# A change to a kernel

A Trainium2 kernel in raw Bass. Each change is traced through the code before it is run; then its result is given, and at the end why.

## The inputs

From the reference program:

~~~python
D_MODEL = 1024
BATCH = 1
SEQ = 256
DEPTH = 2
GRID_W = 64
CTX_LEN = 256
ROPE_BASE = 10000.0
NORM_EPS = 1e-6
LB_FLOOR = 1e-30
Q_BLOCK = 128
CHUNK = 64
GLA_HEADS = 4
GLA_DK = 32
GLA_DV = 64
GLA_GATE_RANK = 16
GLA_GATE_NORM = 16.0
HG_HEADS = 4
HG_DIM = 64
MLA_HEADS = 4
MLA_Q_RANK = 192
MLA_KV_RANK = 128
MLA_NOPE = 64
MLA_ROPE = 32
MLA_DV = 64
DIFF_HEADS = 4
DIFF_DQK = 32
DIFF_DV = 64
PEER_HEADS = 8
PEER_NKEYS = 128
PEER_N_EXPERTS = PEER_NKEYS * PEER_NKEYS
PEER_DQ = 256
PEER_TOPK = 16
TOKEN_BLOCK = 128
GLA_COLS = (GLA_HEADS * GLA_DK, GLA_HEADS * GLA_DK, GLA_HEADS * GLA_DV, GLA_HEADS * GLA_DV, GLA_GATE_RANK, GLA_GATE_RANK)
HG_COLS = (HG_HEADS * HG_DIM,) * 5
MLA_COLS = (MLA_Q_RANK, MLA_KV_RANK, MLA_ROPE)
DIFF_COLS = (DIFF_HEADS * 2 * DIFF_DQK, DIFF_HEADS * 2 * DIFF_DQK, DIFF_HEADS * DIFF_DV)
MIXER_COLS = (sum(GLA_COLS), sum(HG_COLS), sum(MLA_COLS), sum(DIFF_COLS))
IN_COLS = sum(MIXER_COLS)
~~~

The reference program's inputs, by name, type and shape:

~~~text
x: float32 [1, 256, 1024]
c: float32 [1, 1024]
ctx: float32 [1, 256, 1024]
c_ctx: float32 [1024]
ada_w: float32 [2, 1024, 6144]
ada_b: float32 [2, 6144]
norm_mix_g: float32 [2, 1024]
norm_ffn_g: float32 [2, 1024]
w_in: float32 [2, 1024, 3200]
w_out: float32 [2, 1024, 1024]
gla_gate_w: float32 [2, 2, 16, 128]
gla_gate_b: float32 [2, 2, 128]
gla_norm_g: float32 [2, 64]
hgrn_lb_raw: float32 [2, 256]
hgrn_norm_g: float32 [2, 64]
mla_q_norm_g: float32 [2, 192]
mla_kv_norm_g: float32 [2, 128]
mla_w_uq: float32 [2, 192, 384]
mla_w_ukv: float32 [2, 128, 512]
diff_lambda: float32 [2, 4, 32]
diff_norm_g: float32 [2, 64]
peer_wq: float32 [2, 1024, 2048]
peer_keys: float32 [2, 8, 2, 128, 128]
peer_u: float32 [2, 16384, 1024]
peer_v: float32 [2, 16384, 1024]
final_norm_g: float32 [1024]
~~~

## The kernel

This version passes the check below. Parts that the changes do not touch are left out, as marked.

~~~python
from contextlib import ExitStack
import math
import numpy as np
import concourse.bass as bass
from concourse import mybir
F32 = mybir.dt.float32
F32R = mybir.dt.float32r
U32 = mybir.dt.uint32
I32 = mybir.dt.int32
ALU = mybir.AluOpType
ACT = mybir.ActivationFunctionType
AX = mybir.AxisListType.X
P = 128
# ... lines 14 to 16 left out
DC = D_MODEL // P
CTX = 256
SEQ = 256
T = CTX + SEQ
TT = T // P
DEPTH = 2
# ... lines 23 to 25 left out
GLA_GATE_NORM = 16.0
HG_CHUNKS = 2
LB_FLOOR = 1e-30
DV = 64
HEADS = 4
MLA_Q, MLA_KV, MLA_NOPE, MLA_ROPE = 192, 128, 64, 32
MLA_DQ = MLA_NOPE + MLA_ROPE
DIFF_DQK = 32
# ... lines 34 to 36 left out
HZ = 8
CQ0, CQ1, CKV = 12, 13, 14
DQ, DK = 15, 17
FM = 19
SILU_CHUNKS = 6
TMC = 3 * HEADS * DV
KR0, GZ0 = 64, 96
LEVELS = [64, 32, 16, 8, 4, 2, 1]
NL = len(LEVELS)
HALF = P // 2
# ... lines 47 to 51 left out
PH = 8
NKEY = 128
TOPK = 16
# ... lines 55 to 57 left out
SMALL = 2.0 ** -40
UP = 2.0 ** 60
class Chain:
    def __init__(self, sem):
        self.sem, self.n = sem, 0
# ... lines 63 to 68 left out
def f32(ap):
    return ap.bitcast(F32)
def product(nc, out, w, x, start, stop):
    nc.tensor.matmul(out, w[0], x[0], start=start, stop=False)
    nc.tensor.matmul(out, w[0], x[1], start=False, stop=False)
    return nc.tensor.matmul(out, w[1], x[0], start=False, stop=stop)
def bc(ap, axis, n):
    ap = ap.unsqueeze(axis)
    shape = list(ap.shape)
    shape[axis] = n
    return ap.to_broadcast(shape)
# ... lines 80 to 84 left out
def build(nc, d, out):
    ctx = ExitStack()
    layer_sems = []
    def sem(name):
        layer_sems.append(nc.alloc_semaphore(name=name))
        return layer_sems[-1]
# ... lines 91 to 94 left out
    def sb(st, name, shape, dt=F32):
        return st.enter_context(nc.sbuf_tensor(name, shape, dt))
    with ctx:
        ps = ctx.enter_context(nc.psum_tensor("ps", [P, 8, BANK], F32))
        xT = sb(ctx, "xT", [P, DC, T])
        mods = [sb(ctx, f"mod{l}", [P, 6 * DC, 2]) for l in range(DEPTH)]
        ident = sb(ctx, "ident", [P, P])
        ones = sb(ctx, "ones", [P, P])
# ... lines 103 to 111 left out
        cvec = sb(ctx, "cvec", [P, DC, 2])
        silu_c = sb(ctx, "silu_c", [P, DC, 2])
        sel = sb(ctx, "sel", [P, 2])
        onecol = sb(ctx, "onecol", [P, 1])
        epscol = sb(ctx, "epscol", [P, 1])
        dve_chain = Chain(ctx.enter_context(nc.semaphore("dve_chain")))
        ada_slab_in = [ctx.enter_context(nc.semaphore(f"ada_slab_in{r}")) for r in range(2)]
        ada_bias_in, ada_zeroed, ada_row_mm, ada_row_ev, ada_col_mm = (
            ctx.enter_context(nc.semaphore(f"ada_{x}")) for x in ("bias_in", "zeroed", "row_mm", "row_ev", "col_mm"))
        ada_before = [0, 0]
# ... lines 122 to 127 stand in the diff
                tag = f"ada{l}_{first}"
                self.slab = sb(st, f"{tag}_slab", [P, 2, DC, BANK])
                self.bias = sb(st, f"{tag}_bias", [P, 4 * n])
                self.row = sb(st, f"{tag}_row", [P, 2, BANK])
            def load(self, sp, i):
                c = self.first + i
                if i == 0:
                    sp.dma_start(self.bias[:], d["ada_b"][self.l, :, 4 * c:4 * (c + self.n)]).then_inc(ada_bias_in, 16)
                if i >= 2:
                    sp.wait_ge(ada_row_mm, self.chunks0 + i - 1)
# ... lines 138 to 151 stand in the diff
                        mm = nc.tensor.matmul(ps[32 * q:32 * q + 2, self.banks[i % 2], :], silu_c[:, k, :], self.slab[:, i % 2, k, :],
                                              start=(half == 0), stop=(half == 1))
                mm.then_inc(ada_row_mm, 1)
                if i:
                    self.columns(pe, i - 1)
            def columns(self, pe, i):
                pe.wait_ge(ada_row_ev, self.chunks0 + i + 1)
                for j in range(4):
                    o = 2 * (4 * i + j)
                    mm = nc.tensor.matmul(ps[:, self.banks[2], o:o + 2], self.row[:, i % 2, j * P:(j + 1) * P], sel[:],
                                          start=True, stop=True)
                mm.then_inc(ada_col_mm, 1)
            def evac(self, act, i):
                act.wait_ge(ada_row_mm, self.chunks0 + i + 1)
                if i >= 2:
                    act.wait_ge(ada_col_mm, self.chunks0 + i - 1)
                nc.scalar.activation(self.row[:, i % 2, :], ps[:, self.banks[i % 2], :], ACT.Copy).then_inc(ada_row_ev, 1)
            def add_bias(self, dve):
                dve.wait_ge(ada_bias_in, 16 * (self.part + 1))
                dve.wait_ge(ada_col_mm, self.chunks0 + self.n)
                got = ps[:, self.banks[2], 0:8 * self.n].rearrange("p (n v) -> p n v", v=2)
                nc.vector.tensor_tensor(mods[self.l][:, 4 * self.first:4 * (self.first + self.n)], got, bc(self.bias[:], 2, 2), ALU.add)
        def phase_start(l, first, n):
            loaded = sem("consts_loaded")
            c_in = sem("c_in")
            sel_in = sem("sel_in")
            c_done = sem("c_done")
            const = [(xT, d["xT"]), (ident, d["ident"]), (mean64, d["mean64"]), (rotp, d["rotp"]),
                     (cosT, d["cosT"]), (sinT, d["sinT"]), (mask, d["mask"]), (maskd, d["maskd"]), (iota, d["iota"])]
            with ExitStack() as st:
# ... lines 182 to 197 left out
                    def _(pe):
                        pe.wait_ge(c_done, 1)
                        pe.wait_ge(sel_in, 16)
                        for i in range(n):
                            ada.rows(pe, i)
                        ada.columns(pe, n - 1)
                    @block.scalar
                    def _(act):
                        act.wait_ge(c_in, 16)
                        nc.scalar.activation(silu_c[:], cvec[:], ACT.Silu).then_inc(c_done, 1)
                        for i in range(n):
                            ada.evac(act, i)
                    @block.vector
                    def _(dve):
                        ada.clear(dve)
                        nc.vector.memset(ones[:], 1.0)
                        nc.vector.memset(meanD[:], 1.0 / D_MODEL)
                        nc.vector.memset(onecol[:], 1.0)
                        nc.vector.memset(epscol[:], EPS)
                        ada.add_bias(dve)
        def phase_norm(name, gain, mod, which, lo, dst, parts=None, turned=None):
# ... lines 219 to 223 left out
            with ExitStack() as st:
# ... lines 225 to 227 left out
                with nc.Block() as block:
                    @block.sync
                    def _(sp):
                        sp.dma_start(g[:], gain).then_inc(g_in, 16)
# ... lines 232 to 293 left out
                    def _(pool):
                        if which is None:
                            return
                        for k in range(0, DC, 2):
# ... lines 298 to 311 stand in the diff
                wl = sb(st, f"proj_wl{l}", [P, 2, DC, P], F32R)
# ... lines 313 to 341 stand in the diff
                                cols = slice((n % 2) * TMC // 2, (n % 2 + 1) * TMC // 2)
                                t = slice((n // 2) * P, (n // 2 + 1) * P)
                                mm = product(nc, ps[:, n, 0:TMC // 2], (hp[0][:, k, t], hp[1][:, k, t]),
# ... lines 345 to 347 left out
                            if k < DC - 1:
# ... lines 349 to 492 stand in the diff
            xj = range(1 if t0 else 0, 2)
# ... lines 494 to 496 left out
            zeroed, tot_done, pool_arg, pool_q, x_ready = (
                sem(f"scan_{x}{l}") for x in ("zeroed", "tot_done", "pool_arg", "pool_q", "x_ready"))
            heads = [(0, GLA_DK * h, GLA_DK) for h in range(4)] + [(1 + h // 2, 64 * (h % 2), 64) for h in range(4)]
            first = [0, 2, 3, 4]
            RB = 6
            EN = 2 * (NU + 2)
            with ExitStack() as st:
# ... lines 504 to 539 left out
                with nc.Block() as block:
# ... lines 541 to 553 left out
                    def _(dve):
# ... lines 555 to 584 left out
                        def gather(pr):
                            for u, unit in enumerate(UNITS):
                                for m in range(2):
# ... lines 588 to 600 left out
                                    for j, (dr, i) in enumerate(unit):
                                        L = LEVELS[i]
# ... lines 603 to 683 left out
                    def _(pe):
# ... lines 685 to 744 left out
                        def output(pr):
# ... lines 746 to 749 left out
                            for t in range(t0, TT):
# ... lines 751 to 758 left out
                                for j, (s, part, o) in enumerate(parts):
                                    for m in range(2):
                                        h = 2 * pr + m
                                        sco = sc[:, h % 4, t, :] if part is None else joined(h % 4, part)[:, o:o + P]
                                        mm = nc.tensor.matmul(ps[64 * m:64 * m + 64, 6 + pr % 2, t * P:(t + 1) * P],
                                                              tm[:, s, h * DV:(h + 1) * DV], sco,
                                                              start=(j == 0), stop=(j == len(parts) - 1))
                            mm.then_inc(o_mm, 1)
                        for pr in range(4):
                            scores(pr)
# ... lines 769 to 775 stand in the diff
            (loaded, sq_done, sum_done, n_done, qk_mm, qk_ev, rot_mm, rot_ev, prep_done, lam_e, lam_x, s_done, nm_done, exp_done,
             diag_done, t_done, ptc_done, pv_done, oev_done, root_done) = (
                sem(f"attn_{x}{l}") for x in ("loaded", "sq_done", "sum_done", "n_done", "qk_mm", "qk_ev", "rot_mm", "rot_ev",
# ... lines 779 to 784 left out
            with ExitStack() as st:
# ... lines 786 to 802 left out
                mx = sb(st, f"smax{l}", [P, c0[-1]])
# ... lines 804 to 809 stand in the diff
                with nc.Block() as block:
                    @block.sync
                    def _(sp):
                        sp.dma_start(wq[:, 0], d["w_uq"][l, 0:P]).then_inc(loaded, 16)
                        sp.dma_start(wq[0:64, 1], d["w_uq"][l, P:MLA_Q]).then_inc(loaded, 16)
                        sp.dma_start(wkv[:], d["w_ukv"][l]).then_inc(loaded, 16)
                        sp.dma_start(gq[:, 0:1], d["g_q0"][l]).then_inc(loaded, 16)
# ... lines 817 to 822 stand in the diff
                        nc.scalar.activation(sq[0:64, 1, lo:], fm[0:64, CQ1, lo:], ACT.Square)
                        nc.scalar.activation(sq[:, 2], fm[:, CKV, :], ACT.Square).then_inc(sq_done, 1)
                        act.wait_ge(lam_e, 1)
                        nc.scalar.activation(lame[:], lame[:], ACT.Exp).then_inc(lam_x, 1)
                        act.wait_ge(sum_done, 1)
                        for j, (width, a) in enumerate(((MLA_Q, lo), (MLA_KV, 0))):
                            nc.scalar.activation(rs[:, j, a:], ps[:, j, a:], ACT.Sqrt, scale=1.0 / width,
                                                 bias=epscol[:]).then_inc(root_done, 1)
# ... lines 831 to 839 left out
                        def exps(n):
                            for c in range(ncomp[n]):
# ... lines 842 to 846 left out
                                scale = (MLA_DQ if n < HEADS * nt else DIFF_DQK) ** -0.5
                                nc.scalar.activation(pr[:, n % 2, c, 0:ns], ps[:, 2 * (n % 2) + c, 0:ns], ACT.Exp, scale=scale,
                                                     bias=nm[:, j:j + 1], accum_out=rsum[:, j:j + 1]).then_inc(exp_done, 1)
# ... lines 850 to 855 left out
                        def evac(h):
                            act.wait_ge(pv_done, nt * (h + 1))
                            p0 = 64 * (h % 2)
                            nc.scalar.activation(mix[p0:p0 + 64, 4 + h // 2, lo:], ps[p0:p0 + 64, 6 + h % 2, lo:], ACT.Copy).then_inc(oev_done, 1)
                        exps(0)
                        exps(1)
                        for n in range(NUN):
                            turned(n)
                            if n + 2 < NUN:
# ... lines 865 to 870 stand in the diff
                        pe.wait_ge(sq_done, 1)
                        nc.tensor.matmul(ps[:, 0, lo:], ones[:], sq[:, 0, lo:], start=True, stop=False)
                        nc.tensor.matmul(ps[:, 0, lo:], ones[0:64, :], sq[0:64, 1, lo:], start=False, stop=True)
                        nc.tensor.matmul(ps[:, 1, :], ones[:], sq[:, 2], start=True, stop=True).then_inc(sum_done, 1)
# ... lines 875 to 890 left out
                        for n, (rows, x) in enumerate(rots):
                            if n == 5:
                                pe.wait_ge(qk_ev, HEADS)
                            if n >= 2:
                                pe.wait_ge(rot_ev, n - 1)
                            nc.tensor.matmul(ps[rows, 4 + n % 2, 0:SEQ], rotp[rows, rows], x, start=True, stop=True).then_inc(rot_mm, 1)
                        pe.wait_ge(prep_done, 1)
                        pe.wait_ge(qk_ev, 3 * HEADS)
                        def scores(n):
                            h, t = n // nt, t0 + n % nt
                            ns = T if t >= 2 else CTX
                            for c in range(ncomp[n]):
                                if n >= 2:
                                    pe.wait_ge(exp_done, c0[n - 1])
                                if h < HEADS:
# ... lines 906 to 935 left out
                        for n in range(NUN):
                            turn(n)
                            if n + 2 < NUN:
# ... lines 939 to 944 stand in the diff
                        def step(ins):
                            dve_chain(dve, ins)
                        dve.wait_ge(loaded, 7 * 16)
                        step(nc.vector.tensor_tensor(lamp[:], lamr[:, 0:4:2], lamr[:, 1:4:2], ALU.mult))
                        nc.vector.tensor_reduce(lame[:], lamp[:], AX, ALU.add).then_inc(lam_e, 1)
# ... lines 950 to 970 left out
                        def maxima(n):
                            ns = keys_of[n]
                            scale = (MLA_DQ if n < HEADS * nt else DIFF_DQK) ** -0.5
# ... lines 974 to 978 left out
                        def diagonals(n):
                            for c in range(ncomp[n]):
# ... lines 981 to 986 left out
                                    nc.vector.tensor_scalar(dg[:, n % 2, c], ident[:], rinv[:, j:j + 1], None, ALU.mult).then_inc(diag_done, 1)
# ... lines 988 to 997 stand in the diff
                                maxima(n + 2)
        def phase_post(l, lo, fm, mix, ada_part):
            lam_init = 0.8 - 0.6 * math.exp(-0.3 * l)
            chunks = [0, 1, 2, 3, 6, 7]
            loaded, sq_done, sum_done, root_done = (sem(f"post_{x}{l}") for x in ("loaded", "sq_done", "sum_done", "root_done"))
# ... lines 1003 to 1008 left out
                    def _(sp):
                        sp.dma_start(g[:], d["g_head"][l]).then_inc(loaded, 16)
                        if ada:
                            for i in range(ada.n):
                                ada.load(sp, i)
# ... lines 1014 to 1035 left out
                        def step(ins):
                            dve_chain(dve, ins)
# ... lines 1038 to 1051 left out
        def add_gated(l, k, which, src, lo, hi=T):
# ... lines 1053 to 1073 left out
                    def _(sp):
                        for c in range(DC):
                            if c >= RW:
                                sp.wait_ge(lo_done, c - RW + 1)
                            sp.dma_start(slab[:, c % RW], d["w_out"][l, c]).then_inc(w_in[c % RW], 16)
# ... lines 1079 to 1100 left out
                    def _(pool):
                        for c in range(DC):
                            pool.wait_ge(hi_done, c + 1)
                            nc.gpsimd.tensor_tensor(wl[:, c % 2], slab[:, c % RW], f32(wh[:, c % 2]), ALU.subtract).then_inc(lo_done, 1)
                    @block.vector
                    def _(dve):
                        for k in range(DC):
                            dve.wait_ge(xhi_done, k + 1)
                            nc.vector.tensor_tensor(xl[:, k, :], mix[:, k, lo:], f32(xh[:, k, :]), ALU.subtract).then_inc(xlo_done, 1)
                        for c in range(DC):
                            dve.wait_ge(mm_done, c + 1)
                            add_gated(l, c, 2, ps[:, c % 4, :], lo).then_inc(ev_done, 1)
        def phase_route(l, lo, hp, ada_part, sparse, eid, eidT, gate, iT=None, jT=None, gT=None):
# ... lines 1114 to 1234 left out
                    def _(pool):
                        for c in range(HP):
                            pool.wait_ge(hi_done, c + 1)
                            nc.gpsimd.tensor_tensor(wl[:, c % 2], slab[:, c % RW], f32(wh[:, c % 2]), ALU.subtract).then_inc(lo_done, 1)
                    @block.vector
                    def _(dve):
                        def step(ins):
                            dve_chain(dve, ins)
# ... lines 1243 to 1397 left out
        def phase_stream(l, lo, hp, hT):
# ... lines 1399 to 1402 left out
            NS = PH * TOPK
            R = 18
            AHEAD = 32
# ... lines 1406 to 1459 left out
                    def _(sp):
                        for c in range(HP):
                            if c >= RW:
                                sp.wait_ge(lo_done, c - RW + 1)
                            sp.dma_start(slab[:, c % RW], d["w_pq"][l, c]).then_inc(w_in[c % RW], 16)
                            if c == 0:
                                sp.dma_start(kT[:], d["keysT"][l]).then_inc(k_in, 16)
# ... lines 1467 to 1583 left out
                        def evac(t):
                            act.wait_ge(quad_mm, 32 * (t + 1))
                            for half in range(2):
                                nc.scalar.activation(hT[:, t, half * BANK:(half + 1) * BANK], ps[:, 6 + half, :],
                                                     ACT.Copy).then_inc(acc_ev, 1)
# ... lines 1589 to 1596 left out
                        def step(ins):
                            dve_chain(dve, ins)
# ... lines 1599 to 1688 left out
        def phase_mixed(l, hp, hT, eid, eidT, gate):
# ... lines 1690 to 1692 left out
            NS = PH * TOPK
# ... lines 1694 to 1942 left out
        for l in range(DEPTH):
            last_layer = l == DEPTH - 1
            lo = CTX if last_layer else 0
            with ExitStack() as st:
                mix = sb(st, f"mix{l}", [P, DC, T])
                with ExitStack() as st1:
# ... lines 1949 to 1963 stand in the diff
                nt = 2
                own = [sb(st, f"h2_{x}{l}", [P, DC, T - CTX], F32R) for x in ("hi", "lo")]
                hT = sb(st, f"hT{l}", [P, nt, D_MODEL])
                if last_layer:
                    hp = [(CTX, T, *own)]
# ... lines 1969 to 1973 left out
                else:
                    eid, eidT = (sb(st, f"{x}{l}", [P, nt, PH * TOPK], U32) for x in ("eid", "eidT"))
                    gate = sb(st, f"gate{l}", [P, nt, PH * TOPK])
                    with ExitStack() as st1:
                        iT, jT, gT = (sb(st1, f"{x}T{l}", [P, T - CTX]) for x in "ijg")
                        with ExitStack() as st2:
                            hp = [(0, CTX, *(sb(st2, f"h2c_{x}{l}", [P, DC, CTX], F32R) for x in ("hi", "lo"))), (CTX, T, *own)]
# ... lines 1981 to 1994 left out
                def _(sp):
                    sp.dma_start(out, y[:, :, CTX:T]).then_inc(stored, 16)
                    sp.wait_ge(stored, 16)
# ... lines 1998 to 2077 left out
~~~

## The check

Each version is built for the chip and then run in the instruction-level simulator with its race detector on. The run must end, and the outputs must be finite and agree with the reference within bounds. A version can fail by a data race, a semaphore race, a deadlock, NaN or inf, wrong values, a read of memory that it has not written, or a refusal by the build. The simulator fills memory that was never written with NaN and refuses most reads of bytes that still belong to an earlier tile.

## Change 1, to the kernel above

~~~diff
--- before.py
+++ after.py
@@ -122,6 +122,7 @@
         class AdaPart:
             def __init__(self, st, l, first, n, banks):
                 self.l, self.first, self.n, self.banks = l, first, n, banks
+                self.single = banks[0] == banks[1]
                 self.chunks0, self.part = ada_before
                 ada_before[0] += n
                 ada_before[1] += 1
@@ -138,14 +139,16 @@
                 src = d["ada_w"][self.l, :, c * BANK:(c + 1) * BANK].rearrange("(k p) n -> p k n", p=P)
                 sp.dma_start(self.slab[:, i % 2], src).then_inc(ada_slab_in[i % 2], 16)
             def clear(self, dve):
-                for r in range(2):
-                    nc.vector.memset(ps[:, self.banks[r], :], 0.0).then_inc(ada_zeroed, 1)
+                for r in range(1 if self.single else 2):
+                    zeroed = nc.vector.memset(ps[:, self.banks[r], :], 0.0)
+                zeroed.then_inc(ada_zeroed, 1)
             def rows(self, pe, i):
                 pe.wait_ge(ada_slab_in[i % 2], 16 * ((self.chunks0 + i) // 2 + 1))
-                if i < 2:
-                    pe.wait_ge(ada_zeroed, 2 * self.part + i + 1)
+                ahead = 1 if self.single else 2
+                if i < ahead:
+                    pe.wait_ge(ada_zeroed, self.part + 1)
                 else:
-                    pe.wait_ge(ada_row_ev, self.chunks0 + i - 1)
+                    pe.wait_ge(ada_row_ev, self.chunks0 + i + 1 - ahead)
                 for half in range(2):
                     for q in range(4):
                         k = 4 * half + q
@@ -298,14 +301,18 @@
                             pool.wait_ge(hi_done, k + 1)
                             for a, b, hi, low in parts:
                                 nc.gpsimd.tensor_tensor(low[:, k, :], dst[:, k, a:b], f32(hi[:, k, :]), ALU.subtract)
-        def phase_proj(l, lo, hp, fm, tm):
-            RW = 4
+        def phase_proj(l, lo, hp, fm, tm, hk, cum, mix):
+            RW = 3
             NT = 2 * TT
+            order = [HZ, HZ + 1, HZ + 2, HZ + 3, CQ1] + [c for c in range(FM) if c not in (HZ, HZ + 1, HZ + 2, HZ + 3, CQ1)]
             w_in = [sem(f"proj_w_in{l}_{r}") for r in range(RW)]
             t_in = [sem(f"projt_w_in{l}_{r}") for r in range(2)]
             hi_done, lo_done, mm_done, ev_done, thi_done, tlo_done, tmm_done, tend = (
                 sem(f"proj_{x}{l}") for x in ("hi", "lo", "mm", "ev", "thi", "tlo", "tmm", "tend"))
+            loaded, z_done, z_read, e_ready, e_done, f_ready, l_done = (
+                sem(f"gates_{x}{l}") for x in ("loaded", "z_done", "z_read", "e_ready", "e_done", "f_ready", "l_done"))
             own = [lo if c in (0, 1, 2, 3, HQ, HQ + 1, GQ, CQ0, DQ, DQ + 1) else 0 for c in range(FM)]
+            Z_AT, GATE_AT = 6, 5
             with ExitStack() as st:
                 slab = sb(st, f"proj_slab{l}", [P, RW, DC, P])
                 wh = sb(st, f"proj_wh{l}", [P, 2, DC, P], F32R)
@@ -313,29 +320,50 @@
                 tslab = sb(st, f"proj_tslab{l}", [P, 2, TMC])
                 th = sb(st, f"proj_th{l}", [P, 2, TMC], F32R)
                 tl = sb(st, f"proj_tl{l}", [P, 2, TMC], F32R)
+                lg = sb(st, f"lg{l}", [P, 6, T])
+                e, r = mix[:, 0:4, :], mix[:, 4:8, :]
+                spare = tm.rearrange("p a n -> p (a n)").rearrange("p (a n) -> p a n", n=T)
+                m, ea = spare[:, 0:4, :], spare[:, 4:6, :]
+                a = sb(st, f"gate_a{l}", [P, 2, T])
+                wg = sb(st, f"gate_w{l}", [P, 2, P])
+                bg = sb(st, f"gate_b{l}", [P, 2])
+                lbr = sb(st, f"lb_raw{l}", [P, DEPTH, HG_CHUNKS])
+                lbe = sb(st, f"lb_exp{l}", [P, DEPTH, HG_CHUNKS])
+                lbs = sb(st, f"lb_sum{l}", [P, 4, HG_CHUNKS])
                 with nc.Block() as block:
                     @block.sync
                     def _(sp):
-                        for c in range(FM):
-                            if c >= RW:
-                                sp.wait_ge(lo_done, c - RW + 1)
-                            sp.dma_start(slab[:, c % RW], d["w_fm"][l, c]).then_inc(w_in[c % RW], 16)
+                        for p, c in enumerate(order):
+                            if p >= RW:
+                                sp.wait_ge(lo_done, p - RW + 1)
+                            sp.dma_start(slab[:, p % RW], d["w_fm"][l, c]).then_inc(w_in[p % RW], 16)
+                            if p == RW - 1:
+                                sp.dma_start(wg[GZ0:P], d["gate_w"][l]).then_inc(loaded, 16)
+                                sp.dma_start(bg[:], d["gate_b"][l]).then_inc(loaded, 16)
+                                sp.dma_start(lbr[:], d["lb_raw"]).then_inc(loaded, 16)
                         for k in range(DC):
                             if k >= 2:
                                 sp.wait_ge(tlo_done, k - 1)
                             sp.dma_start(tslab[:, k % 2], d["w_tm"][l, :, k, :]).then_inc(t_in[k % 2], 16)
                     @block.tensor
                     def _(pe):
-                        for c in range(FM):
-                            pe.wait_ge(lo_done, c + 1)
-                            if c >= 4:
-                                pe.wait_ge(ev_done, c - 3)
-                            a = own[c]
+                        for p, c in enumerate(order):
+                            pe.wait_ge(lo_done, p + 1)
+                            if p >= 4:
+                                pe.wait_ge(ev_done, p - 3)
+                            x = own[c]
                             for k in range(DC):
-                                mm = product(nc, ps[:, c % 4, 0:T - a], (wh[:, c % 2, k, :], wl[:, c % 2, k, :]),
-                                             (hp[0][:, k, a:T], hp[1][:, k, a:T]), k == 0, k == DC - 1)
+                                mm = product(nc, ps[:, p % 4, 0:T - x], (wh[:, p % 2, k, :], wl[:, p % 2, k, :]),
+                                             (hp[0][:, k, x:T], hp[1][:, k, x:T]), k == 0, k == DC - 1)
                             mm.then_inc(mm_done, 1)
+                            if p == Z_AT:
+                                pe.wait_ge(loaded, 48)
+                                pe.wait_ge(ev_done, order.index(CQ1) + 1)
+                                for k in range(2):
+                                    nc.tensor.matmul(ps[:, 4 + k, :], wg[GZ0:P, k, :], fm[GZ0:P, CQ1, :],
+                                                     start=True, stop=True).then_inc(z_done, 1)
                         pe.wait_ge(ev_done, FM)
+                        pe.wait_ge(z_read, 1)
                         for k in range(DC):
                             pe.wait_ge(tlo_done, k + 1)
                             for n in range(NT):
@@ -349,144 +377,125 @@
                                 mm.then_inc(tmm_done, 1)
                     @block.scalar
                     def _(act):
-                        def evac(c):
-                            act.wait_ge(mm_done, c + 1)
-                            a = own[c]
-                            nc.scalar.activation(fm[:, c, a:T], ps[:, c % 4, 0:T - a], ACT.Silu if c < SILU_CHUNKS else ACT.Copy,
+                        def evac(p):
+                            act.wait_ge(mm_done, p + 1)
+                            c = order[p]
+                            x = own[c]
+                            nc.scalar.activation(fm[:, c, x:T], ps[:, p % 4, 0:T - x], ACT.Silu if c < SILU_CHUNKS else ACT.Copy,
                                                  scale=GLA_DK ** -0.5 if c == GQ else 1.0).then_inc(ev_done, 1)
-                        for c in range(FM):
-                            act.wait_ge(w_in[c % RW], 16 * (c // RW + 1))
-                            if c >= 2:
-                                act.wait_ge(mm_done, c - 1)
-                            nc.scalar.activation(wh[:, c % 2], slab[:, c % RW], ACT.Copy).then_inc(hi_done, 1)
-                            if c:
-                                evac(c - 1)
+                        for p in range(FM):
+                            act.wait_ge(w_in[p % RW], 16 * (p // RW + 1))
+                            if p >= 2:
+                                act.wait_ge(mm_done, p - 1)
+                            nc.scalar.activation(wh[:, p % 2], slab[:, p % RW], ACT.Copy).then_inc(hi_done, 1)
+                            if p:
+                                evac(p - 1)
+                            if p == GATE_AT + 2:
+                                act.wait_ge(e_ready, 1)
+                                nc.scalar.activation(lbe[:], lbe[:], ACT.Exp).then_inc(e_done, 1)
+                                act.wait_ge(e_ready, 2)
+                                nc.scalar.activation(e, e, ACT.Exp).then_inc(e_done, 1)
+                            if p == GATE_AT + 4:
+                                act.wait_ge(e_ready, 3)
+                                nc.scalar.activation(ea, ea, ACT.Exp).then_inc(e_done, 1)
+                                act.wait_ge(e_done, 3)
+                                nc.scalar.activation(ea, ea, ACT.Ln, bias=onecol[:], scale=1.0).then_inc(l_done, 1)
                         evac(FM - 1)
                         for k in range(DC):
                             act.wait_ge(t_in[k % 2], 16 * (k // 2 + 1))
                             if k >= 2:
                                 act.wait_ge(tmm_done, k - 1)
                             nc.scalar.activation(th[:, k % 2], tslab[:, k % 2], ACT.Copy).then_inc(thi_done, 1)
+                            if k == 1:
+                                act.wait_ge(f_ready, 1)
+                                nc.scalar.activation(r, r, ACT.Ln).then_inc(l_done, 1)
                     @block.vector
                     def _(dve):
-                        for c in range(FM):
-                            dve.wait_ge(hi_done, c + 1)
-                            nc.vector.tensor_tensor(wl[:, c % 2], slab[:, c % RW], f32(wh[:, c % 2]), ALU.subtract).then_inc(lo_done, 1)
+                        def step(ins):
+                            dve_chain(dve, ins)
+                        def gates():
+                            dve.wait_ge(loaded, 48)
+                            step(nc.vector.tensor_tensor(lbs[:, 0], lbr[:, 0], lbr[:, 1], ALU.max))
+                            nc.vector.tensor_tensor(lbe[:], lbr[:], bc(lbs[:, 0], 1, DEPTH), ALU.subtract).then_inc(e_ready, 1)
+                            dve.wait_ge(ev_done, 4)
+                            nc.vector.tensor_scalar(e, fm[:, HZ:HZ + 4, :], -1.0, 80.0, ALU.mult, ALU.min).then_inc(e_ready, 1)
+                            yield
+                            for k in range(2):
+                                dve.wait_ge(z_done, k + 1)
+                                step(nc.vector.tensor_scalar(a[:, k], ps[:, 4 + k, :], bg[:, k:k + 1], None, ALU.add))
+                            yield
+                            nc.vector.scalar_tensor_tensor(out=ea, in0=a[:], scalar=-1.0, in1=a[:],
+                                                           op0=ALU.mult, op1=ALU.min).then_inc(e_ready, 1)
+                            yield
+                            dve.wait_ge(e_done, 1)
+                            step(nc.vector.tensor_tensor(lbs[:, 0], lbe[:, 0], lbe[:, 1], ALU.add))
+                            step(nc.vector.reciprocal(lbs[:, 1], lbs[:, 0]))
+                            step(nc.vector.tensor_tensor(lbe[:], lbe[:], bc(lbs[:, 1], 1, DEPTH), ALU.mult))
+                            nc.vector.tensor_copy(lbs[:, 0], lbe[:, 0]).then_inc(z_read, 1)
+                            for i in range(1, l + 1):
+                                dve.wait_ge(z_read, 1)
+                                step(nc.vector.tensor_tensor(lbs[:, 0], lbs[:, 0], lbe[:, i], ALU.add))
+                            dve.wait_ge(z_read, 1)
+                            step(nc.vector.tensor_tensor(lbs[:, 1], lbs[:, 0], lbe[:, 0], ALU.subtract))
+                            step(nc.vector.tensor_scalar(lbs[:, 2], lbs[:, 1], -1.0, 1.0, ALU.mult, ALU.add))
+                            step(nc.vector.tensor_scalar(lbs[:, 3], lbs[:, 1], LB_FLOOR, None, ALU.max))
+                            yield
+                            dve.wait_ge(e_done, 2)
+                            step(nc.vector.tensor_scalar(r, e, 1.0, None, ALU.add))
+                            yield
+                            for j in range(4):
+                                step(nc.vector.reciprocal(r[:, j], r[:, j]))
+                                yield
+                            for j in range(4):
+                                c = j % 2
+                                nc.vector.scalar_tensor_tensor(out=hk[:, j], in0=e[:, j], scalar=lbs[:, 2, c:c + 1],
+                                                               in1=r[:, j], op0=ALU.mult, op1=ALU.mult)
+                            yield
+                            for j in range(4):
+                                c = j % 2
+                                step(nc.vector.tensor_scalar(r[:, j], r[:, j], lbs[:, 2, c:c + 1], lbs[:, 3, c:c + 1],
+                                                             ALU.mult, ALU.add))
+                            yield
+                            step(nc.vector.tensor_scalar(m, r, SMALL, None, ALU.is_lt))
+                            step(nc.vector.tensor_scalar(e, m, UP - 1.0, 1.0, ALU.mult, ALU.add))
+                            yield
+                            nc.vector.tensor_tensor(r, r, e, ALU.mult).then_inc(f_ready, 1)
+                            yield
+                            dve.wait_ge(l_done, 1)
+                            step(nc.vector.scalar_tensor_tensor(out=a[:], in0=a[:], scalar=0.0, in1=ea,
+                                                                op0=ALU.min, op1=ALU.subtract))
+                            for k in range(2):
+                                step(nc.vector.tensor_scalar(lg[:, 3 * k], a[:, k], 1.0 / GLA_GATE_NORM, None, ALU.mult))
+                            yield
+                            dve.wait_ge(l_done, 2)
+                            for k in range(2):
+                                step(nc.vector.scalar_tensor_tensor(
+                                    out=lg[:, 3 * k + 1:3 * k + 3], in0=m[:, 2 * k:2 * k + 2], scalar=-60.0 * math.log(2.0),
+                                    in1=r[:, 2 * k:2 * k + 2], op0=ALU.mult, op1=ALU.add))
+                            nc.vector.memset(cum[:, :, :, 0:1], 0.0)
+                            yield
+                            for s in range(6):
+                                for t in range(TT):
+                                    nc.vector.tensor_tensor_scan(cum[:, s, t, 1:P + 1], ones[:], lg[:, s, t * P:(t + 1) * P],
+                                                                 0.0, ALU.mult, ALU.add)
+                                yield
+                        gate = gates()
+                        for p in range(FM):
+                            dve.wait_ge(hi_done, p + 1)
+                            nc.vector.tensor_tensor(wl[:, p % 2], slab[:, p % RW], f32(wh[:, p % 2]), ALU.subtract).then_inc(lo_done, 1)
+                            if p >= GATE_AT:
+                                next(gate)
                         for k in range(DC):
                             dve.wait_ge(thi_done, k + 1)
                             nc.vector.tensor_tensor(tl[:, k % 2], tslab[:, k % 2], f32(th[:, k % 2]), ALU.subtract).then_inc(tlo_done, 1)
+                            if k:
+                                next(gate)
+                        for _ in gate:
+                            pass
                         for n in range(NT):
                             dve.wait_ge(tend, n + 1)
                             cols = slice((n % 2) * TMC // 2, (n % 2 + 1) * TMC // 2)
                             nc.vector.tensor_copy(tm[:, n // 2, cols], ps[:, n, 0:TMC // 2])
-        def phase_gates(l, fm, hk, cum, ada_part):
-            loaded, z_done, e_ready, e_done, f_ready, l_done = (
-                sem(f"gates_{x}{l}") for x in ("loaded", "z_done", "e_ready", "e_done", "f_ready", "l_done"))
-            with ExitStack() as st:
-                lg = sb(st, f"lg{l}", [P, 6, T])
-                e = sb(st, f"gate_e{l}", [P, 4, T])
-                r = sb(st, f"gate_r{l}", [P, 4, T])
-                m = sb(st, f"gate_m{l}", [P, 4, T])
-                a = sb(st, f"gate_a{l}", [P, 2, T])
-                ea = sb(st, f"gate_ea{l}", [P, 2, T])
-                wg = sb(st, f"gate_w{l}", [P, 2, P])
-                bg = sb(st, f"gate_b{l}", [P, 2])
-                lbr = sb(st, f"lb_raw{l}", [P, DEPTH, HG_CHUNKS])
-                lbe = sb(st, f"lb_exp{l}", [P, DEPTH, HG_CHUNKS])
-                lbs = sb(st, f"lb_sum{l}", [P, 4, HG_CHUNKS])
-                ada = AdaPart(st, *ada_part, (2, 3, 4)) if ada_part else None
-                with nc.Block() as block:
-                    @block.sync
-                    def _(sp):
-                        sp.dma_start(wg[GZ0:P], d["gate_w"][l]).then_inc(loaded, 16)
-                        sp.dma_start(bg[:], d["gate_b"][l]).then_inc(loaded, 16)
-                        sp.dma_start(lbr[:], d["lb_raw"]).then_inc(loaded, 16)
-                        if ada:
-                            for i in range(ada.n):
-                                ada.load(sp, i)
-                    @block.tensor
-                    def _(pe):
-                        pe.wait_ge(loaded, 48)
-                        for k in range(2):
-                            nc.tensor.matmul(ps[:, k, :], wg[GZ0:P, k, :], fm[GZ0:P, CQ1, :],
-                                             start=True, stop=True).then_inc(z_done, 1)
-                        if ada:
-                            for i in range(ada.n):
-                                ada.rows(pe, i)
-                            ada.columns(pe, ada.n - 1)
-                    @block.scalar
-                    def _(act):
-                        act.wait_ge(e_ready, 1)
-                        nc.scalar.activation(lbe[:], lbe[:], ACT.Exp).then_inc(e_done, 1)
-                        act.wait_ge(e_ready, 2)
-                        nc.scalar.activation(e[:], e[:], ACT.Exp).then_inc(e_done, 1)
-                        act.wait_ge(e_ready, 3)
-                        nc.scalar.activation(ea[:], ea[:], ACT.Exp).then_inc(e_done, 1)
-                        act.wait_ge(e_done, 3)
-                        nc.scalar.activation(ea[:], ea[:], ACT.Ln, bias=onecol[:], scale=1.0).then_inc(l_done, 1)
-                        if ada:
-                            ada.evac(act, 0)
-                        act.wait_ge(f_ready, 1)
-                        nc.scalar.activation(r[:], r[:], ACT.Ln).then_inc(l_done, 1)
-                        if ada:
-                            for i in range(1, ada.n):
-                                ada.evac(act, i)
-                    @block.vector
-                    def _(dve):
-                        def step(ins):
-                            dve_chain(dve, ins)
-                        if ada:
-                            ada.clear(dve)
-                        dve.wait_ge(loaded, 48)
-                        step(nc.vector.tensor_tensor(lbs[:, 0], lbr[:, 0], lbr[:, 1], ALU.max))
-                        nc.vector.tensor_tensor(lbe[:], lbr[:], bc(lbs[:, 0], 1, DEPTH), ALU.subtract).then_inc(e_ready, 1)
-                        nc.vector.tensor_scalar(e[:], fm[:, HZ:HZ + 4, :], -1.0, 80.0, ALU.mult, ALU.min).then_inc(e_ready, 1)
-                        for k in range(2):
-                            dve.wait_ge(z_done, k + 1)
-                            step(nc.vector.tensor_scalar(a[:, k], ps[:, k, :], bg[:, k:k + 1], None, ALU.add))
-                        nc.vector.scalar_tensor_tensor(out=ea[:], in0=a[:], scalar=-1.0, in1=a[:],
-                                                       op0=ALU.mult, op1=ALU.min).then_inc(e_ready, 1)
-                        dve.wait_ge(e_done, 1)
-                        step(nc.vector.tensor_tensor(lbs[:, 0], lbe[:, 0], lbe[:, 1], ALU.add))
-                        step(nc.vector.reciprocal(lbs[:, 1], lbs[:, 0]))
-                        step(nc.vector.tensor_tensor(lbe[:], lbe[:], bc(lbs[:, 1], 1, DEPTH), ALU.mult))
-                        step(nc.vector.tensor_copy(lbs[:, 0], lbe[:, 0]))
-                        for i in range(1, l + 1):
-                            step(nc.vector.tensor_tensor(lbs[:, 0], lbs[:, 0], lbe[:, i], ALU.add))
-                        step(nc.vector.tensor_tensor(lbs[:, 1], lbs[:, 0], lbe[:, 0], ALU.subtract))
-                        step(nc.vector.tensor_scalar(lbs[:, 2], lbs[:, 1], -1.0, 1.0, ALU.mult, ALU.add))
-                        step(nc.vector.tensor_scalar(lbs[:, 3], lbs[:, 1], LB_FLOOR, None, ALU.max))
-                        dve.wait_ge(e_done, 2)
-                        step(nc.vector.tensor_scalar(r[:], e[:], 1.0, None, ALU.add))
-                        step(nc.vector.reciprocal(r[:], r[:]))
-                        for j in range(4):
-                            c = j % 2
-                            nc.vector.scalar_tensor_tensor(out=hk[:, j], in0=e[:, j], scalar=lbs[:, 2, c:c + 1],
-                                                           in1=r[:, j], op0=ALU.mult, op1=ALU.mult)
-                        for j in range(4):
-                            c = j % 2
-                            step(nc.vector.tensor_scalar(r[:, j], r[:, j], lbs[:, 2, c:c + 1], lbs[:, 3, c:c + 1],
-                                                         ALU.mult, ALU.add))
-                        step(nc.vector.tensor_scalar(m[:], r[:], SMALL, None, ALU.is_lt))
-                        step(nc.vector.tensor_scalar(e[:], m[:], UP - 1.0, 1.0, ALU.mult, ALU.add))
-                        nc.vector.tensor_tensor(r[:], r[:], e[:], ALU.mult).then_inc(f_ready, 1)
-                        dve.wait_ge(l_done, 1)
-                        step(nc.vector.scalar_tensor_tensor(out=a[:], in0=a[:], scalar=0.0, in1=ea[:],
-                                                            op0=ALU.min, op1=ALU.subtract))
-                        for k in range(2):
-                            step(nc.vector.tensor_scalar(lg[:, 3 * k], a[:, k], 1.0 / GLA_GATE_NORM, None, ALU.mult))
-                        dve.wait_ge(l_done, 2)
-                        for k in range(2):
-                            step(nc.vector.scalar_tensor_tensor(
-                                out=lg[:, 3 * k + 1:3 * k + 3], in0=m[:, 2 * k:2 * k + 2], scalar=-60.0 * math.log(2.0),
-                                in1=r[:, 2 * k:2 * k + 2], op0=ALU.mult, op1=ALU.add))
-                        nc.vector.memset(cum[:, :, :, 0:1], 0.0)
-                        for s in range(6):
-                            for t in range(TT):
-                                nc.vector.tensor_tensor_scan(cum[:, s, t, 1:P + 1], ones[:], lg[:, s, t * P:(t + 1) * P],
-                                                             0.0, ALU.mult, ALU.add)
-                        if ada:
-                            ada.add_bias(dve)
         def phase_scan(l, lo, fm, tm, hk, cum, mix):
             t0 = lo // P
             nt = TT - t0
@@ -769,7 +778,7 @@
                             if pr:
                                 output(pr - 1)
                         output(3)
-        def phase_attn(l, lo, fm, tm, mix):
+        def phase_attn(l, lo, fm, tm, mix, ada_part):
             t0 = lo // P
             nt = TT - t0
             lam_init = 0.8 - 0.6 * math.exp(-0.3 * l)
@@ -804,6 +813,8 @@
                 nm = sb(st, f"nsmax{l}", [P, c0[-1]])
                 rsum = sb(st, f"rsum{l}", [P, c0[-1]])
                 rinv = sb(st, f"rinv{l}", [P, c0[-1]])
+                ada = AdaPart(st, *ada_part, (1, 1, 3)) if ada_part else None
+                ada_units = {2 + 3 * i: i for i in range(ada.n)} if ada else {}
                 rots = [(slice(0, P), fm[:, DQ + j, CTX:T]) for j in range(4)] + \
                        [(slice(KR0, KR0 + 32), fm[KR0:KR0 + 32, CQ1, CTX:T])] + \
                        [(slice(KR0, KR0 + 32), qh[KR0:KR0 + 32, h, CTX:T]) for h in range(HEADS)]
@@ -817,6 +828,9 @@
                         sp.dma_start(gq[0:64, 1:2], d["g_q1"][l]).then_inc(loaded, 16)
                         sp.dma_start(gkv[:], d["g_kv"][l]).then_inc(loaded, 16)
                         sp.dma_start(lamr[:], d["lam"][l].partition_broadcast(P)).then_inc(loaded, 16)
+                        if ada:
+                            for i in range(ada.n):
+                                ada.load(sp, i)
                     @block.scalar
                     def _(act):
                         nc.scalar.activation(sq[:, 0, lo:], fm[:, CQ0, lo:], ACT.Square)
@@ -865,6 +879,8 @@
                                 exps(n + 2)
                             if n % nt == 1 and n > nt:
                                 evac(n // nt - 1)
+                            if n in ada_units:
+                                ada.evac(act, ada_units[n])
                         evac(2 * HEADS - 1)
                     @block.tensor
                     def _(pe):
@@ -939,6 +955,10 @@
                                 scores(n + 2)
                             if n:
                                 values(n - 1)
+                            if n in ada_units:
+                                ada.rows(pe, ada_units[n])
+                            if ada and n == 2 + 3 * ada.n:
+                                ada.columns(pe, ada.n - 1)
                         values(NUN - 1)
                     @block.vector
                     def _(dve):
@@ -988,10 +1008,15 @@
                                 else:
                                     nc.vector.tensor_scalar(dg[:, n % 2, c], ident[:], rinv[:, j:j + 1], nlam[:], ALU.mult, ALU.mult)\
                                         .then_inc(diag_done, 1)
+                        if ada:
+                            dve.wait_ge(qk_ev, 3 * HEADS)
+                            ada.clear(dve)
                         maxima(0)
                         maxima(1)
                         diagonals(0)
                         for n in range(NUN):
+                            if ada and n == 2 + 3 * ada.n + 1:
+                                ada.add_bias(dve)
                             if n + 1 < NUN:
                                 diagonals(n + 1)
                             if n + 2 < NUN:
@@ -1949,15 +1974,14 @@
                     fm = sb(st1, f"fm{l}", [P, FM, T])
                     tm = sb(st1, f"tm{l}", [P, TT, TMC])
                     with ExitStack() as st2:
-                        hp = [sb(st2, f"h_{x}{l}", [P, DC, T], F32R) for x in ("hi", "lo")]
-                        phase_norm(f"norm_mix{l}", d["norm_mix_g"][l], mods[l], 0, 0, mix, [(0, T, *hp)])
-                        phase_proj(l, lo, hp, fm, tm)
-                    with ExitStack() as st2:
                         hk = sb(st2, f"hk{l}", [P, 4, T])
                         cum = sb(st2, f"cum{l}", [P, 6, TT, P + 1])
-                        phase_gates(l, fm, hk, cum, (0, 4, 4) if l == 0 else None)
+                        with ExitStack() as st3:
+                            hp = [sb(st3, f"h_{x}{l}", [P, DC, T], F32R) for x in ("hi", "lo")]
+                            phase_norm(f"norm_mix{l}", d["norm_mix_g"][l], mods[l], 0, 0, mix, [(0, T, *hp)])
+                            phase_proj(l, lo, hp, fm, tm, hk, cum, mix)
                         phase_scan(l, lo, fm, tm, hk, cum, mix)
-                    phase_attn(l, lo, fm, tm, mix)
+                    phase_attn(l, lo, fm, tm, mix, (0, 4, 4) if l == 0 else None)
                     phase_post(l, lo, fm, mix, (0, 8, 4) if l == 0 else None)
                 phase_out(l, lo, mix)
             with ExitStack() as st:
~~~

### Trace

1. Diff, in order.
- `AdaPart`: `self.single`; `clear` increments `ada_zeroed` once; `rows` waits on `self.part + 1` or on `ada_row_ev`.
- `phase_proj`: takes hk, cum, mix; RW 4 to 3; a new `order`; gate work merged in. PSUM banks 4, 5; e/r live in `mix`, m/ea in `tm`; semaphores loaded, z_done, z_read, e_ready, e_done, f_ready, l_done.
- `phase_gates` removed.
- `phase_attn`: ada part on banks (1, 1, 3), with loads, `rows`, `evac`, `columns`, `clear`, `add_bias`.
- Driver: hk and cum allocated before hp; ada part (0, 4, 4) moved to attention.

2. Projection ring. Load p waits `lo_done` p-2, so slab p%3 was last read by p-3, already counted. p=3 waits 1; p=18 waits 16. `w_in[p % 3]` reaches 16*(p//3+1), with one DMA in flight per semaphore. wh/wl p%2 are rewritten after `mm_done` p-1, which covers p-2. Closed.

3. Does the generator stall or run out? DVE calls `next` for p=5..18 (14 calls) and k=1..7 (7 calls). Yields: loaded, z, ea, lbs, r=e+1 (5), four reciprocals (9), hk, affine, m/e, f_ready, lg (14), l_done 2 (15), six scans (21). So 21 calls meet 21 yields and no StopIteration arises.

4. Deadlock in the merged stream? p=5: `dve.wait_ge(ev_done, 4)` needs evac(3), which ACT issues at p=4. p=6: z_done needs PE past p=6, fed by lo_done 7, incremented just before; PE also needs ev_done 5, from ACT at p=5. ACT p=7 wants e_ready 2 (DVE p=5). ACT p=9 wants e_ready 3 (DVE p=7). DVE p=8 wants e_done 1 and p=9 e_done 2, both from ACT p=7. ACT k=1 wants f_ready (DVE p=17) after incrementing thi_done 2. DVE k=1 then gets l_done 2. No cycle.

5. PSUM in projection: z matmuls write banks 4 and 5, DVE reads each after z_done, and token-major matmuls reuse banks 0..7 only after `pe.wait_ge(z_read, 1)`. That increment follows the bank reads in the in-order DVE stream. Closed.

6. Borrowed memory. `tm` is 4*768 = 3072 floats, which is 6*512, so m takes 0..3 and ea 4..5. tm proper is written by DVE only after the generator is exhausted; the ACT accesses of ea ended before l_done 1, which DVE awaited. `mix` is dead after the norm's block. ea, m, e and r are each written before being read.

7. Space during projection, per partition: xT 16384, mods 768, mix 16384, fm 38912, tm 12288, hk 8192, cum 12384, hp 32768, slab 12288, wh+wl 16384, tslab+th+tl 18432, lg 12288, a 4096, wg 1024, small 72: 202664 bytes. The Trainium skill (SBUF) gives about 208 KiB usable, leaving about 10,200 for constants. Their shapes (mask, maskd and others) are in left-out lines. The seven square 512-byte tensors, two tables and the small ones come to about 5.6 KiB, so the total cannot be completed here; nothing printed shows an overflow.

8. Ada in attention, layer 0: nt=4, NUN=32, `ada_units` = {2:0, 5:1, 8:2, 11:3}. Scores use bank `2 * (n % 2) + c`. MLA units 0..15 have one component, so banks 0 and 2; banks 1 and 3 are idle. From n=16 two components use 0, 1 and 2, 3. Start: `clear` zeroes bank 1 after qk_ev 12, past the RMS sums. rows(0) waits `part + 1`, matching one increment per part. rows(1) waits ada_row_ev chunks0+1, so evac(0) has read bank 1.

9. Is bank 1 free for scores(16)? It waits `exp_done, c0[15]`, through exps(14), which ACT issues at its n=12, after evac(3) at n=11. Closed by ACT order.

10. Is bank 3 free for scores(17)? PE at n=14: turn(14), scores(16), values(13), then `ada.columns(pe, ada.n - 1)` writes columns 24..31 of bank 3. PE at n=15: turn(15), then scores(17), whose c=1 goes to bank 2*1+1 = 3. The only printed wait is `exp_done, c0[16]` = 16, meaning exps of units 0..15.

11. Who reads the ada result in bank 3? DVE at n == 15: `ada.add_bias(dve)`, waiting for `ada_col_mm`, reads `ps[:, 3, 0:32]`. Could a PE wait imply it? exps(15) needs maxima(15), run by DVE at loop 13. turn(15) needs diagonals(15), run at loop 14 before add_bias. Transposed probabilities and output evacuations are made by ACT. DVE's first increments after add_bias come from diagonals(16) and maxima(17); diagonals(16) serves turn(16), and maxima(17) itself needs scores(17). Printed waits before scores(17) depend on nothing later than DVE's loop 14.

12. Lines 906 onward of scores and turn are left out; their shown semaphores belong to the old schedule, and no diff line adds a wait on add_bias. So the matmul's write and the vector read of bank 3 stay unordered. The Trainium skill (PSUM) says that a TensorE write and a VectorE access on one bank and quadrant can collide.

13. Remaining: `evac` row i%2 waits col_mm i-1, and the slab ring waits row_mm; both hold. add_bias and columns themselves are ordered, and no cycle arises, since columns(3) needs only evac(3).

14. Weighing: the projection merge closes. The unordered pair in bank 3 at the MLA-to-DIFF changeover is a fault in the happens-before relation on every schedule. Wrong mods values would be only its possible consequence. The unseen constants leave a smaller risk of a space refusal. The forecast is a race report on bank 3 in layer 0 attention.

Verdict before the run: it fails with a data race (chance of passing: 12 in 100).

### Result

The version failed with a data race.

~~~text
PsumBankConflict: PSUM bank conflict (core 0): DVE READ(ps) and the earlier PE WRITE(ps) both use PSUM bank 3, partitions 0-31, and nothing orders them: the earlier instruction is PE instruction #1530 and engine DVE is only synchronized with PE instructions through #1524.
Prior Instruction I-3361 :  PE Matmult wait:S[attn_exp_done0]>=16 out=[dt.float32@ps_set+1536:[[4096, 128], [1, 256]]] in=[dt.float32@fm0_set+320000:[[9728, 32], [1, 256]], dt.float32@fm0_set+319104:[[9728, 32], [1, 128]]] start_tensor_calc=True stop_tensor_calc=True tile_size=(32, 128) tile_position=(32, 0)  update:S[attn_s_done0]++1
Current Instruction I-3855 : DVE TensorTensor wait:S[ada_col_mm]>=8 out=[dt.float32@mod0_set+32:[[96, 128], [1, 32]]] in=[dt.float32@ps_set+1536:[[4096, 128], [1, 32]], dt.float32@ada0_4_bias_set:[[16, 128], [1, 16], [0, 2]]] op=AluOpType.add 
~~~

## Trying a fix

Steps 10 to 12 found this: I-3361 is scores(17) in bank 3, waiting only for `attn_exp_done0` >= 16; I-3855 is `add_bias`, reading bank 3. The repair must put that read before maxima(15), which the wait for count 16 already covers; `columns` must move earlier with it.

~~~diff
--- before.py
+++ after.py
@@ -958,5 +958,5 @@
                             if n in ada_units:
                                 ada.rows(pe, ada_units[n])
-                            if ada and n == 2 + 3 * ada.n:
+                            if ada and n == 3 * ada.n:
                                 ada.columns(pe, ada.n - 1)
                         values(NUN - 1)
@@ -1016,5 +1016,5 @@
                         diagonals(0)
                         for n in range(NUN):
-                            if ada and n == 2 + 3 * ada.n + 1:
+                            if ada and n == 3 * ada.n + 1:
                                 ada.add_bias(dve)
                             if n + 1 < NUN:
~~~

`columns(3)` now follows rows(3) at n = 12 and needs only evac(3), at ACT's n = 11. `add_bias` precedes maxima(15) at DVE's n = 13, and exps(15) needs that maximum, so count 16 orders the read before scores(17). No cycle appears, and no semaphore or memory is added. The likely wait of exps on maxima stands in left-out lines. Later phases have not run yet, so a hidden fault or wrong values remain a modest risk. Chance of passing: 86 in 100.

The patched version passed the check.

The run confirms that the two moves order the bank 3 read before scores(17) without a deadlock; the patched version was not run on a chip. The patch cures the fault and adds no wait. It keeps the ada part in attention, with `columns` and `add_bias` each two units earlier. The order rests on left-out lines in which exps(15) presumably waits for maxima(15), as the printed `bias=nm[:, j:j + 1]` requires. Neither move was tested alone. The text before the run says that the repair must put the read before maxima(15), which is too strict. By step 11, turn(15), which PE issues before scores(17), needs diagonals(15), so a read placed before diagonals(15) at DVE's n = 14 would also be ordered, and there `columns` could stay at n = 14. A wait of PE on a semaphore that `add_bias` increments would order the two as well. The place before diagonals(15) was not tried. It is the place ahead of diagonals(14), at the head of DVE's n = 13, that makes `columns` move: at n = 14, `columns` would follow turn(14), which needs diagonals(14), and DVE issues that after the moved `add_bias`.

## Why change 1 failed

The rule that decides the case is that an engine which reuses a PSUM bank has to be ordered after the last reader, not only after the producer. A wait of DVE on `ada_col_mm` orders the read after `columns`; it does nothing for the later scores matmul on PE.

In the original kernel `phase_gates` gave the part banks 2, 3, 4, which no other printed instruction of that block used.

The Trainium skill (PSUM) says that a TensorE write and a VectorE read in one bank and quadrant collide if they happen at the same time. The matmul's 256 columns also cover the 32 being read, so on a chip the values read could be wrong (not run).

The trace in hindsight. Steps 10 and 11 decided it, and both hold. Step 11 also held the key to the repair: exps(15) needs maxima(15), which DVE runs at loop 13. Step 12 set aside the left-out lines of `scores`; the instruction in the message, with its single wait, confirms that choice. Step 7 could not total the constants in left-out lines. The program reached the simulator, so space did not stop the build. The patched version leaves the merged projection of steps 2 to 6 as it was, and it passed.

To carry over. When side work is moved into a pipelined phase and leaves a result in a PSUM bank idle only for part of it, find the first later unit that writes that bank and check that its engine is ordered after the reader, not merely after the producer. A wait that is already there can give that order if the read is placed ahead of what it counts; check then that the producer's work does not itself depend on anything that the reader's engine issues after its wait, and move the producer earlier where it does.
